# A change to a kernel

A Trainium2 kernel in raw Bass. Each change is traced through the code before it is run; then its result is given, and at the end why.

## The inputs

From the reference program:

~~~python
D_MODEL = 1024
BATCH = 1
SEQ = 256
DEPTH = 1
D_MIX = 2 * D_MODEL
ATTN_WIDTH = D_MIX // 2
SB_HEAD_DIM = 64
SB_HEADS = ATTN_WIDTH // SB_HEAD_DIM
SB_BLOCK = 128
SSD_WIDTH = D_MIX - ATTN_WIDTH
SSD_HEAD_DIM = 64
SSD_HEADS = SSD_WIDTH // SSD_HEAD_DIM
SSD_GROUPS = 2
SSD_STATE = 128
SSD_CONV_K = 4
SSD_CHUNK = 128
SSD_CONV_CH = SSD_WIDTH + 2 * SSD_GROUPS * SSD_STATE
IN_SPLITS = (ATTN_WIDTH, ATTN_WIDTH, ATTN_WIDTH, SSD_WIDTH, SSD_WIDTH,
             SSD_GROUPS * SSD_STATE, SSD_GROUPS * SSD_STATE, SSD_HEADS)
D_IN = sum(IN_SPLITS)
MEM_LEN = 256
XA_HEADS = 4
XA_HEAD_DIM = D_MODEL // XA_HEADS
D_FF = 2816
EPS = 1e-6
D_CONV = 512
CONV_GROUPS = 8
CONV_WIDTH = 3
HG_HEADS = 4
HG_KD = 128
HG_VD = 128
D_HG = HG_HEADS * HG_KD
D_MIX_2 = D_CONV + D_HG
D_IN_2 = 3 * D_CONV + 4 * D_HG
CHUNK = 32
PEER_HEADS = 8
N_KEYS = 128
N_EXPERTS = N_KEYS * N_KEYS
D_QUERY = 256
HALF_Q = D_QUERY // 2
PEER_TOPK = 16
TOKEN_BLOCK = 128
_drawn_inputs = setup_inputs
def setup_inputs(seed=0):
    out = dict(first_inputs(seed))
    for name, value in second_inputs(seed + 1).items():
        if name != "x":
            out[name + "_2"] = value
    return out
def setup_inputs(seed=0):
    import zlib
    import numpy as np
    out = dict(_drawn_inputs(seed))
    spreads = {}
    factors = {'ffn1_post_g': 3.427,
     'conv_b': 2.771,
     'ssd_norm_g': 3.692,
     'attn_norm_g': 3.743,
     'mix_post_g': 2.876,
     'xa_pre_g': 3.299,
     'xa_post_g': 3.294,
     'ffn2_pre_g': 11.729,
     'ffn2_post_g': 20.773,
     'norm_mix_2': 3.147,
     'conv_gain_2': 45.72,
     'hg_lb_logits_2': 8.0,
     'hg_gain_2': 22.562,
     'norm_ffn_2': 31.027,
     'norm_f_2': 7.709}
    for name, (base, spread) in spreads.items():
        noise = np.random.default_rng([zlib.crc32(name.encode()), seed]).standard_normal(out[name].shape)
        drawn = base * np.exp(spread * noise) if base else spread * noise
        out[name] = __import__('jax').numpy.asarray(drawn.astype(out[name].dtype))
    for name, factor in factors.items():
        out[name] = (out[name] * factor).astype(out[name].dtype)
    return out
~~~

## The kernel

This version passes the check below. Parts that the changes do not touch are left out, as marked.

~~~python
from contextlib import ExitStack
import numpy as np
import concourse.bass as bass
from concourse import mybir
F32 = mybir.dt.float32
F32R = mybir.dt.float32r
U32 = mybir.dt.uint32
BF16 = mybir.dt.bfloat16
F16 = mybir.dt.float16
ACT = mybir.ActivationFunctionType
ALU = mybir.AluOpType
AX_X = mybir.AxisListType.X
P = 128
SEQ = 256
TT = SEQ // P
D = 1024
KT = D // P
D_FF = 2816
FFN_PANELS = D_FF // 256
FFN_KT = D_FF // P
EPS = 1e-6
BLK = 1024
SLOTS = 4
# ... lines 24 to 42 left out
N_COLS = 157
EXPERT_BLOCKS = 128
TURN = 4
STEP0 = 64
FIRST_GATED = STEP0 + 2
STEPS = EXPERT_BLOCKS - STEP0
GROUP = 4
GROUPS = SEQ // GROUP
HG_CHUNK = 32
XN_OK = {k: 2 * sum(j not in (0, 6) for j in range(k)) for k in range(9)}
GATE_SCALE = 2.0 ** 14
TAIL = 4
# ... lines 55 to 57 left out
        self.engine, self.semaphore, self.count = engine, semaphore, 0
        self.dyn, self.scale = None, 1
# ... lines 60 to 64 left out
        self.dyn, self.scale, self.began = dyn, each, self.count
    def leave(self, times):
        assert self.count - self.began == self.scale
        self.count, self.dyn, self.scale = self.began + times * self.scale, None, 1
def at(static, dyn=None, scale=1):
    return static if dyn is None else dyn * scale + static
def build(nc, stream, w_dt, cols, small_row, rows, x, mem, keys, out):
# ... lines 72 to 74 left out
    def sb(name, shape, kb, dt=F32):
        return nc.alloc_sbuf_tensor_at(name, shape, dt, offset=B0 + int(kb * KB))
    def sem(name):
        return ctx.enter_context(nc.semaphore(name))
    PS = ctx.enter_context(nc.psum_tensor("ps", [P, 4096], F32))
    PAIR = [PS[:, 0:1024], PS[:, 1024:2048]]
    ACC = PS[:, 2048:4096].rearrange("p (t n) -> p t n", t=TT)
    XT_PS = PS[:, 0:2048].rearrange("p (k t) -> p k t", k=KT)
    ACC_LO = PS[:, 0:2048].rearrange("p (t n) -> p t n", t=TT)
    RING = sb("ring", [P, SLOTS, BLK], 0)
    WH = sb("w_high", [P, SLOTS, BLK], 16, F32R)
    WL = sb("w_low", [P, SLOTS, BLK], 32, F32R)
# ... lines 87 to 91 left out
    IDENT = sb("ident", [P, P], 64)
    H = sb("h", [P, TT, D], 65)
    XN = sb("xn", [P, TT, D], 73)
    TMP = sb("tmp", [P, TT, D], 81)
    ROWG = sb("row_gain", [P, D], 89)
    COLS = sb("cols", [P, N_COLS], 93)
    STAT = sb("stat", [P, 64], 93.75)
# ... lines 99 to 101 left out
    HTH = sb("hT_high", [P, FFN_KT, SEQ], 113, F32R)
    HTL = sb("hT_low", [P, FFN_KT, SEQ], 135, F32R)
    SG = sb("silu_gate", [P, 2, TT, 256], 157)
    HN = sb("hidden", [P, 2, TT, 256], 161)
    MEM = sb("mem_sb", [P, TT, D], 165)
# ... lines 107 to 111 left out
    BEFORE = sb("before", [P, P], 95.5)
# ... lines 113 to 167 left out
    IOTA = sb("iota", [P, P], 207)
# ... lines 169 to 175 left out
    ROUTE = sb("route", [P, TT, 4, 128], 74.5)
    GSUM = sb("gate_sum", [P, TT, 8], 64.5)
# ... lines 178 to 184 stand in the diff
    IOTA16 = sb("iota_16", [P, P, 2], 73.5, F16)
    GATE_LOW = sb("gate_low", [P, SEQ], 78.5, F16)
    GELU = sb("gelu_out", [P, 2, SEQ], 75.5)
    GE = sb("expert_w", [P, EXPERT_BLOCKS, SEQ], 79)
    WTH = sb("expert_w_high", [P, 4, SEQ], 48, F32R)
    WTL = sb("expert_w_low", [P, 4, SEQ], 52, F32R)
# ... lines 191 to 193 left out
    SUM = sb("last_sum", [P, TT, D], 173)
# ... lines 195 to 216 left out
    def mixer_dst(n, dyn):
        return R[:, n, :] if dyn is None else R[:, bass.ds(dyn + n, 1), :].rearrange("p a n -> p (a n)")
# ... lines 219 to 224 stand in the diff
    def kv_dst(n):
        kv = XAK[:, 4 * n:4 * n + 4, :] if n < 2 else XAV[:, n - 2, :, :]
        return kv.rearrange("p a b -> p (a b)")
    def gate_of(tt):
        return ROUTE[:, tt, 3, :].rearrange("p (h k) -> p h k", h=8)
# ... lines 230 to 237 stand in the diff
    out_done = sem("out_done")
# ... lines 239 to 244 stand in the diff
    ht_high, ht_low = sem("hT_high_done"), sem("hT_low_done")
    prms_ok, acc0_done = sem("post_rms_ok"), sem("result_tile0_done")
# ... lines 247 to 271 left out
    kept, kept_back, last_added = sem("residual_kept"), sem("residual_back"), sem("last_sum_done")
    ks_ps, ks_sb, hot_one, hot_ok, hot_used = (
        sem("key_scores_psum"), sem("key_scores_copied"), sem("hot_one"), sem("hot_ok"), sem("hot_used"))
    gd_ok, gexp_ok, route_ok, rt_ps, rt_ok = (sem("gate_diff"), sem("gate_exp"), sem("route_ok"), sem("routeT_psum"),
                                              sem("routeT_ok"))
    gate16_ok, gate_high_ok, low1_ok = sem("gate_16_ok"), sem("gate_high_ok"), sem("gate_low_at_key1_ok")
    one1_ok, key1_ok, key2_ok, g_ps = sem("one_at_key1_ok"), sem("gate_at_key1_ok"), sem("one_at_key2_ok"), sem("gates_psum")
# ... lines 279 to 284 left out
    yz_ok, z_silu, y_done = sem("yz_ok"), sem("z_silu"), sem("y_done")
    block = ctx.enter_context(nc.Block())
# ... lines 287 to 294 stand in the diff
        for n in range(2, SLOTS):
            sp.dma_start(RING[:, n, :], stream[n]).then_inc(loaded[n], 16)
        sp.dma_start(MEM[:], mem.rearrange("(t p) d -> p t d", p=P)).then_inc(mem_in, 16)
        sp.dma_start(WDT[:], w_dt).then_inc(small_in, 16)
        sp.dma_start(SMALL[:], small_row[0].partition_broadcast(P)).then_inc(small_in, 16)
        def load(n, dyn=None):
            sp.wait_ge(w_split, at(n - SLOTS + 1, dyn))
            src = stream[n] if dyn is None else stream[bass.ds(dyn + n, 1)].rearrange("a p c -> (a p) c")
            sp.dma_start(RING[:, n % SLOTS, :], src).then_inc(loaded[n % SLOTS], 16)
# ... lines 304 to 306 left out
        sp.wait_ge(final_ok, 1)
        sp.dma_start(out[0:P, :], RESULT[:, 0, :]).then_inc(out_done, 16)
        sp.wait_ge(final_ok, 2)
        sp.dma_start(out[P:SEQ, 0:512], RESULT[:, 1, 0:512]).then_inc(out_done, 16)
        sp.wait_ge(right_final, 1)
        sp.dma_start(out[P:SEQ, 512:1024], RESULT[:, 1, 512:1024]).then_inc(out_done, 16)
        sp.wait_ge(out_done, 48)
    @block.gpsimd
    def _(pool):
        pool.memset(IDENT[:], 0.0).then_inc(ident_zero, 1)
# ... lines 317 to 328 left out
        pool.wait_ge(loaded[SLOTS - 1], 16)
        pool.dma_start(ROWG[:], rows[0].partition_broadcast(P)).then_inc(row_in, 16)
        def row_gain(k):
            pool.wait_ge(h_done, 2 * k)
            pool.dma_start(ROWG[:], rows[k].partition_broadcast(P)).then_inc(row_in, 16)
# ... lines 334 to 336 left out
        def ssd():
            pool.wait_ge(dt_d, 3)
            pool.wait_ge(conv_done, 12)
            def adt(tt):
                pool.tensor_tensor(AU[:], SS[:, 12, tt * 16:tt * 16 + 16].unsqueeze(2).to_broadcast([P, 16, P]),
                                   UPTO[:].unsqueeze(1).to_broadcast([P, 16, P]), ALU.mult).then_inc(au_ok, 1)
# ... lines 343 to 390 left out
        pool.wait_ge(gelu_ok, EXPERT_BLOCKS)
        pool.dma_start(LAST_GAIN[:], rows[4].partition_broadcast(P)).then_inc(row_in, 16)
        pool.wait_ge(weighed, GROUPS)
        pool.wait_ge(kept, 16)
        pool.dma_start(H[:], KEPT.rearrange("(t p) d -> p t d", p=P)).then_inc(kept_back, 16)
    @block.scalar
    def _(act):
        chain = Chain(act, act_chain)
        def split(n0, count, dyn=None):
            for n in range(n0, n0 + count):
                act.wait_ge(loaded[n % SLOTS], at(16 * (n // SLOTS + 1), dyn, 16 // SLOTS))
                if dyn is not None or n >= SLOTS:
                    act.wait_ge(w_used, at(n - SLOTS + 1, dyn))
                act.activation(WH[:, n % SLOTS, :], RING[:, n % SLOTS, :], ACT.Copy).then_inc(w_high, 1)
# ... lines 405 to 412 left out
        def pre_square(k, src, tt, groups=1, log=False):
            w, n = D // groups, tt * groups
            for g in range(groups):
                chain(act.activation(XN[:, tt, g * w:g * w + w], src[:, tt, g * w:g * w + w], ACT.Square,
                                     accum_out=STAT[:, n + g:n + g + 1]))
# ... lines 418 to 425 left out
        def updated_square(k, tt, update):
            act.wait_ge(h_done, update + tt + 1)
# ... lines 428 to 436 stand in the diff
            act.activation(dst(n, dyn)[:, 0:512], pair[:, 0:512], ACT.Copy).then_inc(evac_a, 1)
        def ffn_up(stage, f):
            b, e = BASE[stage], f * FFN_PANELS
            def silu(p, parity, dyn=None):
                act.wait_ge(w_used, at(b + PB * (p + 1), dyn, PB))
                if dyn is not None or e + p >= 2:
                    act.wait_ge(hidden_done, at(e + p - 1, dyn))
                for tt in range(TT):
                    last = act.activation(SG[:, parity, tt, :], PAIR[parity][:, tt * 512:tt * 512 + 256], ACT.Silu,
                                          scale=ROW_FACTOR[:, tt:tt + 1])
                last.then_inc(silu_done, 1)
            def high(p, parity, dyn=None):
                act.wait_ge(ht_ps, at(e + p + 1, dyn))
                act.activation(HTH[:, bass.ds(at(2 * p, dyn, 2), 2), :] if dyn is not None
                               else HTH[:, 2 * p:2 * p + 2, :],
                               hidden_psum(p).rearrange("p (k t) -> p k t", k=2),
                               ACT.Copy).then_inc(ht_high, 1)
            split(b + PB, PB)
            act.wait_ge(factor_ok, 2 * f + 2)
            silu(0, 0)
            with act.Fori(0, (FFN_PANELS - 3) // 2) as i:
                for p in (2, 3):
                    split(b + PB * p, PB, i * (2 * PB))
                    silu(p - 1, (p - 1) % 2, i * 2)
                    high(p - 2, p % 2, i * 2)
            p = FFN_PANELS - 1
            split(b + PB * p, PB)
            silu(p - 1, (p - 1) % 2)
            high(p - 2, p % 2)
            split(b + PB * FFN_PANELS, PB)
            silu(p, p % 2)
            high(p - 1, (p - 1) % 2)
            high(p, p % 2)
        def post_square(k, tt, scratch=XN, acc=ACC, eps=STAT[:, EPS_COL:EPS_COL + 1]):
# ... lines 471 to 477 left out
        def plain(stage, panels, dst, after=()):
            b = BASE[stage]
            for n in range(panels):
                split(b + PB * (n + 1), PB)
                evac(stage, dst, n, PAIR[n % 2])
                if n < len(after):
# ... lines 484 to 496 stand in the diff
        pre_square(0, H, 0)
        act.wait_ge(x1_in, 16)
        pre_square(0, H, 1)
        act.wait_ge(small_in, 32)
        act.activation(WDTH[:], WDT[:], ACT.Copy).then_inc(wdt_high, 1)
# ... lines 502 to 655 left out
        for tt in range(TT):
# ... lines 657 to 668 left out
        for bank in range(4):
# ... lines 670 to 759 left out
        def halves(t, half):
            return t[:, 2 * half:2 * half + 2, :]
        b = BASE["w_out_2"] + PB
        for half in range(2):
# ... lines 764 to 766 left out
        for half in range(2):
# ... lines 768 to 772 left out
        for half in range(2):
# ... lines 774 to 787 left out
        act.activation(FACTOR[:], PS[:, 1024:1280], ACT.Copy).then_inc(factor_sb, 1)
        def scaled_highs():
            for half in range(2):
                k4 = slice(4 * half, 4 * half + 4)
                act.wait_ge(xs_scaled, 4 * half + 4)
                act.activation(XTH[:, k4, :], XS[:, k4, :], ACT.Copy).then_inc(xs_high, 1)
        plain("peer_q", 4, mixer_dst, (lambda: None, scaled_highs))
        b, m = BASE["peer_u"], BASE["peer_v"]
        def u_tile(n, dyn=None, slot=None):
# ... lines 797 to 801 left out
        def gate_key1(g, dyn=None):
# ... lines 803 to 809 left out
        for tt in range(TT):
# ... lines 811 to 819 left out
        for tt in range(TT):
# ... lines 821 to 823 left out
        u_tile(STEP0)
        u_tile(STEP0 + 1)
# ... lines 826 to 834 stand in the diff
            gate_key1(s - 1)
        with act.Fori(1, STEPS // 4) as i:
            for q in range(4):
                act.wait_ge(prod_ok, at(q - 3, i * 4))
                u_tile(STEP0 + q, i * 4, GELU[:, q % 2, :])
                gate_key1(q - 1, i * 4)
        def high_half(v, tt):
            t = slice(tt * P, (tt + 1) * P)
            act.activation(WTH[:, v, t], GE[:, v, t], ACT.Copy).then_inc(wt_high, 1)
# ... lines 844 to 849 left out
        def high(v, dyn=None):
            slot = GE[:, v, :] if dyn is None else GE[:, bass.ds(dyn + v, 1), :].rearrange("p a t -> p (a t)")
            act.activation(WTH[:, v % 4, :], slot, ACT.Copy).then_inc(wt_high, 1)
# ... lines 853 to 863 left out
        act.wait_ge(last_added, 1)
        chain(act.activation(MEM[:, 0, :], SUM[:, 0, :], ACT.Square, accum_out=STAT[:, 16:17]))
        act.activation(STAT[:, 18:19], STAT[:, 16:17], ACT.Sqrt, scale=1.0 / D, bias=LAST_EPS[:]).then_inc(prms_ok, 1)
# ... lines 867 to 873 stand in the diff
        act.activation(RESULT[:, 1, 0:512], MEM[:, 1, 0:512], ACT.Copy, scale=STAT[:, 21:22]).then_inc(final_ok, 1)
    @block.vector
    def _(dve):
        chain = Chain(dve, dve_chain)
        def split(n0, count, dyn=None):
            for n in range(n0, n0 + count):
                dve.wait_ge(w_high, at(n + 1, dyn))
                dve.tensor_tensor(WL[:, n % SLOTS, :], RING[:, n % SLOTS, :],
                                  WH[:, n % SLOTS, :].bitcast(F32), ALU.subtract).then_inc(w_split, 1)
# ... lines 883 to 893 left out
        def scaled(k, src, tt, groups=1, log=False):
# ... lines 895 to 903 left out
            dve.wait_ge(rms_ok, 2 * k + tt + 1)
            dve.reciprocal(ROW_FACTOR[:, tt:tt + 1], STAT[:, 4 + tt:5 + tt]).then_inc(factor_ok, 1)
# ... lines 906 to 914 stand in the diff
            dve.wait_ge(w_used, at(BASE[stage] + PB * (n + 1), dyn, PB))
            dve.tensor_copy(dst(n, dyn)[:, 512:1024], pair[:, 512:1024]).then_inc(evac_d, 1)
        def ffn_up(stage, f):
            b, e = BASE[stage], f * FFN_PANELS
            def hidden(p, parity, dyn=None):
                dve.wait_ge(silu_done, at(e + p + 1, dyn))
                if dyn is not None or e + p >= 2:
                    dve.wait_ge(ht_ps, at(e + p - 1, dyn))
                for tt in range(TT):
                    last = dve.scalar_tensor_tensor(HN[:, parity, tt, :], PAIR[parity][:, tt * 512 + 256:tt * 512 + 512],
                                                    ROW_FACTOR[:, tt:tt + 1], SG[:, parity, tt, :], ALU.mult, ALU.mult)
                last.then_inc(hidden_done, 1)
            def low(p, parity, dyn=None):
                dve.wait_ge(ht_high, at(e + p + 1, dyn))
                w = bass.ds(at(2 * p, dyn, 2), 2) if dyn is not None else slice(2 * p, 2 * p + 2)
                dve.tensor_tensor(HTL[:, w, :], hidden_psum(p).rearrange("p (k t) -> p k t", k=2),
                                  HTH[:, w, :].bitcast(F32), ALU.subtract).then_inc(ht_low, 1)
            split(b + PB, PB)
            dve.wait_ge(factor_ok, 2 * f + 2)
            hidden(0, 0)
            with dve.Fori(0, (FFN_PANELS - 3) // 2) as i:
                for p in (2, 3):
                    split(b + PB * p, PB, i * (2 * PB))
                    hidden(p - 1, (p - 1) % 2, i * 2)
                    low(p - 2, p % 2, i * 2)
            p = FFN_PANELS - 1
            split(b + PB * p, PB)
            hidden(p - 1, (p - 1) % 2)
            low(p - 2, p % 2)
            split(b + PB * FFN_PANELS, PB)
            hidden(p, p % 2)
            low(p - 1, (p - 1) % 2)
            low(p, p % 2)
# ... lines 948 to 950 left out
        def post_add(k, tt, factor, acc=ACC):
# ... lines 952 to 955 left out
            dve.scalar_tensor_tensor(H[:, tt, :], TMP[:, tt, :], factor, H[:, tt, :],
                                     ALU.mult, ALU.add).then_inc(h_done, 1)
# ... lines 958 to 960 left out
        def plain(stage, panels, dst, after=()):
            b = BASE[stage]
            for n in range(panels):
                split(b + PB * (n + 1), PB)
                evac(stage, dst, n, PAIR[n % 2])
                if n < len(after):
                    after[n]()
        def kv_evac(n):
            evac(f"kv{n}", lambda *_: kv_dst(n), 0, KV_PAIR[n])
# ... lines 970 to 978 stand in the diff
        dve.wait_ge(small_in, 32)
        dve.wait_ge(wdt_high, 1)
        dve.tensor_tensor(WDTL[:], WDT[:], WDTH[:].bitcast(F32), ALU.subtract).then_inc(wdt_ok, 1)
        ffn_up("ffn1_up", 0)
# ... lines 983 to 1194 left out
        for tt in range(TT):
# ... lines 1196 to 1199 left out
        for tt in range(TT):
# ... lines 1201 to 1211 left out
        for bank in range(4):
# ... lines 1213 to 1309 left out
        for tt in range(TT):
# ... lines 1311 to 1338 left out
        def halves(t, half):
# ... lines 1340 to 1343 left out
        for half in range(2):
            dve.tensor_tensor(halves(Y, half), halves(Y, half), halves(BG, half), ALU.mult).then_inc(c2_d, 1)
        split(b, 1)
        for half in range(2):
# ... lines 1348 to 1352 left out
        for half in range(2):
# ... lines 1354 to 1357 left out
        def add_product(tt, w=slice(0, D)):
# ... lines 1359 to 1420 left out
        for tt in range(TT):
# ... lines 1422 to 1434 left out
            dve.tensor_tensor(gate_of(tt), CTOP[:, tt, :, :], CTOP[:, tt, :, 0:1].to_broadcast([P, 8, 16]),
                              ALU.subtract).then_inc(gd_ok, 1)
            if tt:
                dve.wait_ge(hot_used, 2 * tt)
            for p in range(2):
                dve.tensor_tensor(HOT[:, p, :, :], CDIGF[:, tt, p, :].unsqueeze(2).to_broadcast([P, 128, 16]),
                                  IOTA[:, 0:16].unsqueeze(1).to_broadcast([P, 128, 16]),
                                  ALU.is_equal).then_inc(hot_one, 1)
# ... lines 1443 to 1457 left out
        for tt in range(TT):
            dve.tensor_tensor(gate_of(tt), gate_of(tt),
                              GSUM[:, tt, :].unsqueeze(2).to_broadcast([P, 8, 16]), ALU.mult).then_inc(gate16_ok, 1)
        for tt in range(TT):
            dve.wait_ge(gate16_ok, tt + 1)
            dve.tensor_copy(GATE16[:, tt, :], ROUTE[:, tt, 3, :]).then_inc(gate16_ok, 1)
        for tt in range(TT):
            dve.wait_ge(gate16_ok, tt + 3)
            dve.tensor_copy(ROUTE[:, tt, 2, :], GATE16[:, tt, :]).then_inc(gate_high_ok, 1)
        for tt in range(TT):
            dve.wait_ge(gate_high_ok, tt + 1)
            dve.tensor_tensor(ROUTE[:, tt, 3, :], ROUTE[:, tt, 3, :], ROUTE[:, tt, 2, :],
                              ALU.subtract).then_inc(route_ok, 1)
        def pairs(row, g, dyn):
            t = bass.ds(at(GROUP * g, dyn, GROUP), GROUP)
            return row[:, t].rearrange("p (a b) -> p a b", b=2).unsqueeze(2).to_broadcast([P, GROUP // 2, P, 2])
        def hot1(g, dyn=None):
            if dyn is not None or g >= 1:
                dve.wait_ge(key1_ok, at(g, dyn))
                dve.wait_ge(low1_ok, at(g, dyn))
            dve.tensor_tensor(OAE[:], IOTA16[:].unsqueeze(1).to_broadcast([P, GROUP // 2, P, 2]),
                              pairs(KEY_T[:, 0, :], g, dyn), ALU.is_equal).then_inc(one1_ok, 1)
# ... lines 1480 to 1489 stand in the diff
                dve.wait_ge(g_ps, at(g - 1, dyn))
            dve.tensor_tensor(OAL[:, g % 2, :, :, :], OAE[:], pairs(GATE_LOW, g, dyn), ALU.mult).then_inc(low1_ok, 1)
        def weigh(g, dyn=None, blocks=None):
            dve.wait_ge(g_ps, at(g + 1, dyn))
            if blocks:
                dve.wait_ge(prod_ok, at(g + blocks, dyn))
            w = GE[:, :, bass.ds(at(GROUP * g, dyn, GROUP), GROUP)]
            o = 1024 + g % 2 * 512
            dve.scalar_tensor_tensor(w, PS[:, o:o + 512].rearrange("p (t n) -> p n t", n=P), 1.0 / GATE_SCALE, w,
                                     ALU.mult, ALU.mult).then_inc(weighed, 1)
        def block_weighed(s, dyn=None, late=True):
            dve.wait_ge(gelu_ok, at(STEP0 + s + 1, dyn))
# ... lines 1502 to 1507 left out
        dve.wait_ge(rt_ok, 2)
# ... lines 1509 to 1520 left out
        weigh(0)
        hot2(2)
        hot1(2)
        with dve.Fori(1, STEPS // 4) as i:
# ... lines 1525 to 1534 stand in the diff
        hot2(STEPS - 1)
        def low_half(v, tt):
            t = slice(tt * P, (tt + 1) * P)
            dve.wait_ge(wt_high, 4 * tt + v + 1)
            dve.tensor_tensor(WTL[:, v, t], GE[:, v, t], WTH[:, v, t].bitcast(F32), ALU.subtract).then_inc(wt_low, 1)
        low_half(0, 0)
        low_half(1, 0)
        dve.memset(LAST_EPS[:], EPS).then_inc(eps_ok, 1)
# ... lines 1543 to 1550 left out
        def low(v, dyn=None):
            dve.wait_ge(wt_high, at(v + 5, dyn))
            slot = GE[:, v, :] if dyn is None else GE[:, bass.ds(dyn + v, 1), :].rearrange("p a t -> p (a t)")
            dve.tensor_tensor(WTL[:, v % 4, :], slot, WTH[:, v % 4, :].bitcast(F32), ALU.subtract).then_inc(wt_low, 1)
# ... lines 1555 to 1563 left out
        dve.tensor_tensor(SUM[:, 0, :], ACC[:, 0, :], H[:, 0, :], ALU.add).then_inc(last_added, 1)
        post_inverse(4, 0)
        dve.scalar_tensor_tensor(RESULT[:, 0, :], SUM[:, 0, :], STAT[:, 20:21], LAST_GAIN[:], ALU.mult, ALU.mult
                                 ).then_inc(final_ok, 1)
# ... lines 1568 to 1577 stand in the diff
        dve.scalar_tensor_tensor(RESULT[:, 1, 512:1024], SUM[:, 1, 512:1024], STAT[:, 21:22], LAST_GAIN[:, 512:1024],
                                 ALU.mult, ALU.mult).then_inc(right_final, 1)
    @block.tensor
    def _(pe):
        def product(out, high, low, w_hi, w_lo, start, stop):
            pe.matmul(out, high, w_hi, start=start, stop=False, skip_group_check=True)
            pe.matmul(out, low, w_hi, start=False, stop=False, skip_group_check=True)
            return pe.matmul(out, high, w_lo, start=False, stop=stop, skip_group_check=True)
        def turn_tile(k, tt, kts=range(KT)):
            if k == 0:
                pe.wait_ge(ident_ok, 1)
                pe.wait_ge(x1_in if tt else x_in, 16)
            elif k == 6:
                pe.wait_ge(h_done, 5 + tt)
            elif k == 8 and tt and 0 in kts:
                pe.wait_ge(left_added, 1)
            elif k == 8:
                pe.wait_ge(h_done, 9 + tt)
            else:
                pe.wait_ge(xn_ok, XN_OK[k] + tt + 1)
            rows = H if k in (0, 6, 8) else XN
# ... lines 1599 to 1607 stand in the diff
        def panel_tokens(n0, pair, dyn=None, blocks=range(PB), high=XTH, low=XTL):
            for b in blocks:
                s = (n0 + b) % SLOTS
                pe.wait_ge(w_split, at(n0 + b + 1, dyn))
# ... lines 1612 to 1618 left out
        def panel_features(n0, pair, dyn=None, blocks=range(PB), high=XTH, low=XTL, norm=None):
            for b in blocks:
                s = (n0 + b) % SLOTS
                pe.wait_ge(w_split, at(n0 + b + 1, dyn))
# ... lines 1623 to 1629 left out
        def plain(stage, kinds, norm):
            for n, kind in enumerate(kinds):
                if n >= 2:
                    pe.wait_ge(evac_a, EVAC[stage] + n - 1)
                    pe.wait_ge(evac_d, EVAC[stage] + n - 1)
                if n:
                    (panel_tokens if kind == "t" else panel_features)(BASE[stage] + PB * n, PAIR[n % 2])
                else:
                    panel_features(BASE[stage], PAIR[0], norm=norm)
        def panel_by_tile(b, norm, turn_after):
            for tt in range(TT):
# ... lines 1641 to 1650 stand in the diff
                    if tt:
                        last.then_inc(w_used, 1)
                    elif n == turn_after:
                        turn_tile(norm, 1)
        def ffn_up(stage, f, norm, turn_after):
            b, e = BASE[stage], f * FFN_PANELS
            def up(p, parity, dyn=None):
                if dyn is not None or e + p >= 2:
                    pe.wait_ge(hidden_done, at(e + p - 1, dyn))
                panel_tokens(b + PB * p, PAIR[parity], None if dyn is None else dyn * PB)
            def turn(p, parity, dyn=None):
                pe.wait_ge(hidden_done, at(e + p + 1, dyn))
                if dyn is not None or e + p >= 2:
                    pe.wait_ge(ht_low, at(e + p - 1, dyn))
                for ft in range(2):
                    for tt in range(TT):
                        o = ft * SEQ + tt * P
                        last = pe.transpose(hidden_psum(p)[:, o:o + P], HN[:, parity, tt, ft * P:(ft + 1) * P], IDENT[:])
                last.then_inc(ht_ps, 1)
            if e:
                pe.wait_ge(hidden_done, e - 1)
            panel_by_tile(b, norm, turn_after)
            up(1, 1)
            turn(0, 0)
            with pe.Fori(0, (FFN_PANELS - 3) // 2) as i:
                for p in (2, 3):
                    up(p, p % 2, i * 2)
                    turn(p - 1, (p - 1) % 2, i * 2)
            p = FFN_PANELS - 1
            up(p, p % 2)
            turn(p - 1, (p - 1) % 2)
            pe.wait_ge(ht_low, e + FFN_PANELS - 2)
            down = stage.replace("up", "down")
            rows_product(down, FFN_KT, range(2))
            turn(p, p % 2)
            rows_product(down, FFN_KT, range(2, 6))
            pe.wait_ge(ht_low, e + FFN_PANELS)
        def row_block(stage, kt, tt, high, low, acc, kts):
            n, t = BASE[stage] + kt, slice(tt * P, (tt + 1) * P)
            for half in range(2):
                w = slice(half * 512, half * 512 + 512)
                last = product(acc[:, tt, w], high[:, kt % high.shape[1], t], low[:, kt % high.shape[1], t],
                               WH[:, n % SLOTS, w], WL[:, n % SLOTS, w], kt == 0, kt == kts - 1)
            return last
        def rows_product(stage, kts, part, high=HTH, low=HTL, acc=ACC, norm=None):
            for kt in part:
                pe.wait_ge(w_split, BASE[stage] + kt + 1)
# ... lines 1698 to 1704 stand in the diff
                    pe.wait_ge(halves, 5 + (kt - kts + TAIL) // 2)
# ... lines 1706 to 1711 stand in the diff
            (panel_features if n < 2 else panel_tokens)(BASE[f"kv{n}"], KV_PAIR[n], None, blocks, MTH, MTL)
# ... lines 1713 to 1720 stand in the diff
        turn_tile(1, 1)
        rows_product("ffn1_down", FFN_KT, range(11, FFN_KT - TAIL))
        rows_tail("ffn1_down", FFN_KT)
# ... lines 1724 to 1810 left out
        for kt in range(KT):
# ... lines 1812 to 1817 left out
        for tt in range(TT):
# ... lines 1819 to 1831 left out
        for tt in range(TT):
# ... lines 1833 to 1913 left out
        for tt in range(TT):
# ... lines 1915 to 1920 left out
        for half in range(2):
# ... lines 1922 to 1939 left out
                last.then_inc(xo_ps, 1)
        for kt in range(4):
# ... lines 1942 to 1949 stand in the diff
        turn_tile(7, 0)
        def late(n, blocks=range(PB)):
# ... lines 1952 to 1972 left out
        def chunk_kv(tt):
            for j in range(4 - tt):
                rows = slice(HG_CHUNK * j, HG_CHUNK * (j + 1))
# ... lines 1976 to 1980 left out
        def head_products(tt):
# ... lines 1982 to 1986 left out
            for n in range(max(1, 4 * tt), 4 * tt + 4):
                rows = slice(HG_CHUNK * (n % 4), HG_CHUNK * (n % 4 + 1))
# ... lines 1989 to 2026 left out
        for half in range(2):
# ... lines 2028 to 2032 left out
        for kt in range(4, 8):
# ... lines 2034 to 2037 left out
        for half in range(2):
# ... lines 2039 to 2072 left out
        def u_block(n, dyn=None):
# ... lines 2074 to 2076 left out
            pe.wait_ge(w_split, at(b + n + 1, dyn))
# ... lines 2078 to 2087 left out
        for tt in range(TT):
# ... lines 2089 to 2096 left out
        with pe.Fori(1, STEP0 // 4) as i:
            for n in range(4):
                u_block(n, i * 4)
        u_block(STEP0)
        u_block(STEP0 + 1)
# ... lines 2102 to 2111 stand in the diff
            pe.wait_ge(key2_ok, at(g + 1, dyn))
            pe.wait_ge(low1_ok, at(g + 1, dyn))
            if dyn is not None or g >= 2:
# ... lines 2115 to 2133 stand in the diff
            for half in range(2):
                w = slice(half * 512, half * 512 + 512)
                last = product(ACC[:, tt, w], WTH[:, v % 4, t], WTL[:, v % 4, t], WH[:, v % SLOTS, w], WL[:, v % SLOTS, w],
# ... lines 2137 to 2139 left out
        for v in range(4):
            pe.wait_ge(w_split, m + v + 1)
# ... lines 2142 to 2148 left out
        def v_block(v, dyn=None):
            pe.wait_ge(w_split, at(m + v + 1, dyn))
# ... lines 2151 to 2153 left out
        with pe.Fori(1, EXPERT_BLOCKS // 4 - 1) as i:
            for v in range(4):
                v_block(v, i * 4)
        for v in range(EXPERT_BLOCKS - TAIL, EXPERT_BLOCKS):
            pe.wait_ge(w_split, m + v + 1)
# ... lines 2159 to 2169 stand in the diff
    n = w.shape[1] // 512
    return w.reshape(PB, 2, P, n, 512).transpose(3, 0, 2, 1, 4).reshape(n * PB, P, BLK)
# ... lines 2172 to 2177 left out
def kernel(**inputs):
# ... lines 2179 to 2195 left out
    cols = np.concatenate(
# ... lines 2197 to 2217 left out
~~~

## The check

Each version is built for the chip and then run in the instruction-level simulator with its race detector on. The run must end, and the outputs must be finite and agree with the reference within bounds. A version can fail by a data race, a semaphore race, a deadlock, NaN or inf, wrong values, a read of memory that it has not written, or a refusal by the build. The simulator fills memory that was never written with NaN and refuses most reads of bytes that still belong to an earlier tile.

## Change 1, to the kernel above

~~~diff
--- before.py
+++ after.py
@@ -178,7 +178,7 @@
     GATE16 = sb("gate_high_16", [P, TT, 128], 65, F16)
     OAH = sb("gate_high_at_key1", [P, 2, GROUP, P], 64.5, F16)
     OAL = sb("gate_low_at_key1", [P, 2, GROUP // 2, P, 2], 66.5, F16)
-    OB = sb("one_at_key2", [P, 2, GROUP, P], 68.5, F16)
+    OB = sb("one_at_key2", [P, 2, GROUP // 2, P, 2], 68.5, F16)
     OAE = sb("one_at_key1", [P, GROUP // 2, P, 2], 70.5, F16)
     GATE_HIGH = sb("gate_high", [P, SEQ], 71.5)
     KEY_T = sb("keysT", [P, 2, SEQ], 72.5, F16)
@@ -219,6 +219,13 @@
     def xt_psum(k, tt):
         o = 0 if k == 3 else (0 if k in (1, 5) else 2048) + tt * 1024
         return PS[:, o:o + 1024].rearrange("p (k t) -> p k t", k=KT)
+    def by_pairs(k, tt):
+        return k in (0, 6) and tt == 0
+    def xt_tile(k, tt, kt):
+        if by_pairs(k, tt):
+            o = 1024 + kt // 2 * 512 + kt % 2 * P
+            return PS[:, o:o + P]
+        return xt_psum(k, tt)[:, kt, :]
     def hidden_psum(p):
         o = 1024 + (p - 9) * 512 if p >= FFN_PANELS - 2 else 2048 + p % 2 * 512
         return PS[:, o:o + 512]
@@ -230,8 +237,10 @@
     def by_head(t, k):
         return t[:, k % 2, :].rearrange("p (h n) -> p h n", h=2)
     loaded = [sem(f"loaded{i}") for i in range(SLOTS)]
+    first_in, first_high, first_low = sem("first_half_loaded"), sem("first_half_high"), sem("first_half_split")
     w_high, w_split, w_used = sem("w_high_done"), sem("w_split_done"), sem("w_used")
     const_in, x_in, x1_in, mem_in, row_in = sem("const_in"), sem("x_in"), sem("x1_in"), sem("mem_in"), sem("row_in")
+    middle_done, middle_ok = sem("last_middle_done"), sem("last_middle_ok")
     x_right_in, left_done, right_done, left_square, left_ok, left_gained = (
         sem("x_right_in"), sem("last_left_done"), sem("last_right_done"), sem("last_left_square"), sem("last_left_ok"),
         sem("last_left_gained"))
@@ -239,6 +248,7 @@
     ident_zero, ident_ok = sem("ident_zero"), sem("ident_ok")
     act_chain, dve_chain = sem("act_chain"), sem("dve_chain")
     eps_ok, rms_ok, xn_ok, factor_ok = sem("eps_ok"), sem("rms_ok"), sem("xn_ok"), sem("row_factor_ok")
+    xt_pair = sem("xT_psum_first_pairs")
     xt_ps, xt_high, xt_low = sem("xT_psum"), sem("xT_high_done"), sem("xT_low_done")
     evac_a, evac_d = sem("evac_act"), sem("evac_dve")
     silu_done, hidden_done, ht_ps = sem("silu_done"), sem("hidden_done"), sem("hT_psum")
@@ -287,8 +297,8 @@
     @block.sync
     def _(sp):
         sp.dma_start(H[:, 0, 0:512], x[0:P, 0:512]).then_inc(x_in, 16)
-        sp.dma_start(COLS[:], cols).then_inc(const_in, 16)
-        sp.dma_start(RING[:, 0, :], stream[0]).then_inc(loaded[0], 16)
+        sp.dma_start(RING[:, 0, 0:512], stream[0][:, 0:512]).then_inc(first_in, 16)
+        sp.dma_start(RING[:, 0, 512:1024], stream[0][:, 512:1024]).then_inc(loaded[0], 16)
         sp.dma_start(H[:, 0, 512:1024], x[0:P, 512:1024]).then_inc(x_right_in, 16)
         sp.dma_start(RING[:, 1, :], stream[1]).then_inc(loaded[1], 16)
         sp.dma_start(H[:, 1, :], x[P:SEQ, :]).then_inc(x1_in, 16)
@@ -428,9 +438,12 @@
             pre_square(k, H, tt)
         def highs(k, gain, tt, high=XTH, kts=range(KT)):
             for kt in kts:
-                if kt % 4 == 0:
+                if by_pairs(k, tt) and kt < 4:
+                    if kt % 2 == 0:
+                        act.wait_ge(xt_pair, k // 3 + kt // 2 + 1)
+                elif kt % 4 == 0:
                     act.wait_ge(xt_ps, 4 * k + 2 * tt + kt // 4 + 1)
-                act.activation(high[:, kt, tt * P:(tt + 1) * P], xt_psum(k, tt)[:, kt, :], ACT.Copy,
+                act.activation(high[:, kt, tt * P:(tt + 1) * P], xt_tile(k, tt, kt), ACT.Copy,
                                scale=COLS[:, GAIN_COL[gain] + kt:GAIN_COL[gain] + kt + 1]).then_inc(xt_high, 1)
         def evac(stage, dst, n, pair, dyn=None):
             act.wait_ge(w_used, at(BASE[stage] + PB * (n + 1), dyn, PB))
@@ -484,13 +497,18 @@
                     after[n]()
         def kv_evac(n):
             evac(f"kv{n}", lambda *_: kv_dst(n), 0, KV_PAIR[n])
+        act.dma_start(COLS[:], cols).then_inc(const_in, 16)
         act.preload_act_table_set("sqrt_and_others")
         act.wait_ge(eps_ok, 1)
         act.wait_ge(const_in, 16)
         highs(0, "ffn1", 0, kts=range(0, 4))
-        split(0, 1)
+        act.wait_ge(first_in, 16)
+        act.activation(WH[:, 0, 0:512], RING[:, 0, 0:512], ACT.Copy).then_inc(first_high, 1)
+        act.wait_ge(loaded[0], 16)
+        act.activation(WH[:, 0, 512:1024], RING[:, 0, 512:1024], ACT.Copy).then_inc(w_high, 1)
+        split(1, 1)
         highs(0, "ffn1", 0, kts=range(4, 8))
-        split(1, 3)
+        split(2, 2)
         highs(0, "ffn1", 1)
         act.wait_ge(x_in, 16)
         act.wait_ge(x_right_in, 16)
@@ -826,9 +844,10 @@
         for tt in range(TT):
             act.wait_ge(rt_ps, tt + 1)
             t = slice(tt * P, (tt + 1) * P)
-            act.activation(KEY_T[:, :, t], PS[:, 1024:1280].rearrange("p (a n) -> p a n", a=2), ACT.Copy)
-            act.activation(GATE_HIGH[:, t], PS[:, 1280:1408], ACT.Copy)
-            act.activation(GATE_LOW[:, t], PS[:, 1408:1536], ACT.Copy).then_inc(rt_ok, 1)
+            o = 1024 + tt * 512
+            act.activation(KEY_T[:, :, t], PS[:, o:o + 256].rearrange("p (a n) -> p a n", a=2), ACT.Copy)
+            act.activation(GATE_HIGH[:, t], PS[:, o + 256:o + 384], ACT.Copy)
+            act.activation(GATE_LOW[:, t], PS[:, o + 384:o + 512], ACT.Copy).then_inc(rt_ok, 1)
         gate_key1(0)
         for s in (2, 3):
             u_tile(STEP0 + s, slot=GELU[:, s % 2, :])
@@ -867,7 +886,9 @@
         act.wait_ge(last_added, 2)
         act.activation(MEM[:, 1, 0:512], SUM[:, 1, 0:512], ACT.Square, accum_out=STAT[:, 22:23]).then_inc(left_square, 1)
         act.wait_ge(last_added, 3)
-        chain(act.activation(MEM[:, 1, 512:1024], SUM[:, 1, 512:1024], ACT.Square, accum_out=STAT[:, 17:18]))
+        act.activation(MEM[:, 1, 512:768], SUM[:, 1, 512:768], ACT.Square, accum_out=STAT[:, 24:25]).then_inc(left_square, 1)
+        act.wait_ge(last_added, 4)
+        chain(act.activation(MEM[:, 1, 768:1024], SUM[:, 1, 768:1024], ACT.Square, accum_out=STAT[:, 17:18]))
         act.wait_ge(left_ok, 1)
         act.activation(STAT[:, 19:20], STAT[:, 17:18], ACT.Sqrt, scale=1.0 / D, bias=STAT[:, 23:24]).then_inc(prms_ok, 1)
         act.wait_ge(left_gained, 2)
@@ -906,9 +927,12 @@
         def lows(k, gain, tt, high=XTH, low=XTL, kts=range(KT)):
             t = slice(tt * P, (tt + 1) * P)
             for kt in kts:
-                if kt % 4 == 0:
+                if by_pairs(k, tt):
+                    if kt % 2 == 0:
+                        dve.wait_ge(xt_high, 16 * k + 8 * tt + kt + 2)
+                elif kt % 4 == 0:
                     dve.wait_ge(xt_high, 16 * k + 8 * tt + kt + 4)
-                dve.scalar_tensor_tensor(low[:, kt, t], xt_psum(k, tt)[:, kt, :],
+                dve.scalar_tensor_tensor(low[:, kt, t], xt_tile(k, tt, kt),
                                          COLS[:, GAIN_COL[gain] + kt:GAIN_COL[gain] + kt + 1],
                                          high[:, kt, t].bitcast(F32), ALU.mult, ALU.subtract).then_inc(xt_low, 1)
         def evac(stage, dst, n, pair, dyn=None):
@@ -970,9 +994,13 @@
         dve.memset(STAT[:, EPS_COL:EPS_COL + 1], EPS).then_inc(eps_ok, 1)
         dve.wait_ge(const_in, 16)
         lows(0, "ffn1", 0, kts=range(0, 4))
-        split(0, 1)
+        for half, high, low in ((0, first_high, first_low), (1, w_high, w_split)):
+            w = slice(half * 512, half * 512 + 512)
+            dve.wait_ge(high, 1)
+            dve.tensor_tensor(WL[:, 0, w], RING[:, 0, w], WH[:, 0, w].bitcast(F32), ALU.subtract).then_inc(low, 1)
+        split(1, 1)
         lows(0, "ffn1", 0, kts=range(4, 8))
-        split(1, 3)
+        split(2, 2)
         lows(0, "ffn1", 1)
         row_factor(0, 0)
         row_factor(0, 1)
@@ -1480,10 +1508,8 @@
         def hot2(g, dyn=None):
             if dyn is not None or g >= 2:
                 dve.wait_ge(g_ps, at(g - 1, dyn))
-            t = bass.ds(at(GROUP * g, dyn, GROUP), GROUP)
-            dve.tensor_tensor(OB[:, g % 2, :, :], IOTA[:].unsqueeze(1).to_broadcast([P, GROUP, P]),
-                              KEY_T[:, 1, t].unsqueeze(2).to_broadcast([P, GROUP, P]),
-                              ALU.is_equal).then_inc(key2_ok, 1)
+            dve.tensor_tensor(OB[:, g % 2, :, :, :], IOTA16[:].unsqueeze(1).to_broadcast([P, GROUP // 2, P, 2]),
+                              pairs(KEY_T[:, 1, :], g, dyn), ALU.is_equal).then_inc(key2_ok, 1)
         def low1(g, dyn=None):
             dve.wait_ge(one1_ok, at(g + 1, dyn))
             if dyn is not None or g >= 2:
@@ -1525,10 +1551,16 @@
             for q in range(4):
                 block_weighed(q - 1, i * 4)
                 low1(q - 2, i * 4)
-                weigh(q - 3, i * 4, 1)
-                hot2(q - 1, i * 4)
-                split(b + STEP0 + 3 + q, 1, i * 4)
-                hot1(q - 1, i * 4)
+                if q % 2:
+                    split(b + STEP0 + 3 + q, 1, i * 4)
+                    hot1(q - 1, i * 4)
+                    weigh(q - 3, i * 4, 1)
+                    hot2(q - 1, i * 4)
+                else:
+                    weigh(q - 3, i * 4, 1)
+                    hot2(q - 1, i * 4)
+                    split(b + STEP0 + 3 + q, 1, i * 4)
+                    hot1(q - 1, i * 4)
         block_weighed(STEPS - 1)
         low1(STEPS - 2)
         split(m + 3, 1)
@@ -1568,10 +1600,17 @@
         dve.wait_ge(left_done, 1)
         dve.tensor_tensor(SUM[:, 1, 0:512], ACC[:, 1, 0:512], H[:, 1, 0:512], ALU.add).then_inc(last_added, 1)
         dve.wait_ge(left_square, 1)
-        dve.tensor_scalar(STAT[:, 23:24], STAT[:, 22:23], 1.0 / D, EPS, ALU.mult, ALU.add).then_inc(left_ok, 1)
+        dve.tensor_scalar(STAT[:, 23:24], STAT[:, 22:23], 1.0 / D, EPS, ALU.mult, ALU.add).then_inc(middle_ok, 1)
         dve.tensor_tensor(MEM[:, 1, 0:512], SUM[:, 1, 0:512], LAST_GAIN[:, 0:512], ALU.mult).then_inc(left_gained, 1)
+        dve.wait_ge(middle_done, 1)
+        dve.tensor_tensor(SUM[:, 1, 512:1024], ACC[:, 1, 512:1024], H[:, 1, 512:1024], ALU.add).then_inc(last_added, 1)
+        dve.wait_ge(left_square, 2)
+        dve.wait_ge(middle_ok, 1)
+        dve.scalar_tensor_tensor(STAT[:, 23:24], STAT[:, 24:25], 1.0 / D, STAT[:, 23:24], ALU.mult, ALU.add
+                                 ).then_inc(left_ok, 1)
         dve.wait_ge(right_done, 1)
-        dve.tensor_tensor(SUM[:, 1, 512:1024], ACC[:, 1, 512:1024], H[:, 1, 512:1024], ALU.add).then_inc(last_added, 1)
+        dve.wait_ge(last_added, 3)
+        dve.tensor_tensor(SUM[:, 1, 768:1024], PS[:, 0:256], SUM[:, 1, 768:1024], ALU.add).then_inc(last_added, 1)
         dve.wait_ge(prms_ok, 10)
         dve.reciprocal(STAT[:, 21:22], STAT[:, 19:20]).then_inc(left_gained, 1)
         dve.wait_ge(left_gained, 2)
@@ -1599,9 +1638,11 @@
             for kt in kts:
                 if k == 0 and tt == 0 and kt == 4:
                     pe.wait_ge(x_right_in, 16)
-                last = pe.transpose(xt_psum(k, tt)[:, kt, :], rows[:, tt, kt * P:(kt + 1) * P], IDENT[:])
-                if kt % 4 == 3:
-                    last.then_inc(xt_ps, 1)
+                last = pe.transpose(xt_tile(k, tt, kt), rows[:, tt, kt * P:(kt + 1) * P], IDENT[:])
+                if by_pairs(k, tt) and kt in (1, 3):
+                    last.then_inc(xt_pair, 1)
+                elif kt % 4 == 3:
+                    last.then_inc(xt_ps, 2 if by_pairs(k, tt) else 1)
         def turned(k, tt, kts):
             if k is not None:
                 pe.wait_ge(xt_low, 16 * k + 8 * tt + kts)
@@ -1641,10 +1682,14 @@
                 t = slice(tt * P, (tt + 1) * P)
                 for n in range(PB):
                     s = (b + n) % SLOTS
-                    if tt == 0:
+                    if tt == 0 and b + n:
                         pe.wait_ge(w_split, b + n + 1)
                     turned(norm, tt, 2 * n + 2)
                     for kt in (2 * n, 2 * n + 1):
+                        if tt == 0 and b + n == 0:
+                            pe.wait_ge((first_low, w_split)[kt], 1)
+                            if kt:
+                                turn_tile(0, 0, range(4, 8))
                         w = slice((kt % 2) * 512, (kt % 2) * 512 + 512)
                         last = product(PAIR[0][:, tt * 512:(tt + 1) * 512], XTH[:, kt, t], XTL[:, kt, t],
                                        WH[:, s, w], WL[:, s, w], kt == 0, kt == KT - 1)
@@ -1698,7 +1743,7 @@
                 turned(norm, 1, kt % KT + 1)
                 row_block(stage, kt, 0, high, low, acc, kts)
                 row_block(stage, kt, 1, high, low, acc, kts).then_inc(w_used, 1)
-        def rows_tail(stage, kts, high=HTH, low=HTL, acc=ACC, halves=None):
+        def rows_tail(stage, kts, high=HTH, low=HTL, acc=ACC, halves=None, turn=None):
             for kt in range(kts - TAIL, kts):
                 pe.wait_ge(w_split, BASE[stage] + kt + 1)
                 if halves:
@@ -1706,6 +1751,8 @@
                 last = row_block(stage, kt, 0, high, low, acc, kts)
             last.then_inc(acc0_done, 1)
             for kt in range(kts - TAIL, kts):
+                if turn is not None and kt == kts - 1:
+                    turn_tile(turn, 0)
                 row_block(stage, kt, 1, high, low, acc, kts).then_inc(w_used, 1)
         pe.wait_ge(ident_ok, 1)
         def kv_panel(n, blocks=range(PB)):
@@ -1713,8 +1760,8 @@
         def kv_out(n):
             pe.wait_ge(evac_a, EVAC[f"kv{n}"] + 1)
             pe.wait_ge(evac_d, EVAC[f"kv{n}"] + 1)
-        turn_tile(0, 0)
-        ffn_up("ffn1_up", 0, 0, 0)
+        turn_tile(0, 0, range(0, 4))
+        ffn_up("ffn1_up", 0, 0, 1)
         rows_product("ffn1_down", FFN_KT, range(6, 9))
         turn_tile(1, 0)
         rows_product("ffn1_down", FFN_KT, range(9, 11))
@@ -1942,8 +1989,7 @@
             pe.wait_ge(xo_low, kt // 2 + 1)
             rows_product("xa_o", 8, range(kt, kt + 1))
         pe.wait_ge(xo_low, 4)
-        rows_tail("xa_o", 8)
-        turn_tile(6, 0)
+        rows_tail("xa_o", 8, turn=6)
         ffn_up("ffn2_up", 1, 6, 2)
         rows_product("ffn2_down", FFN_KT, range(6, FFN_KT - TAIL))
         rows_tail("ffn2_down", FFN_KT)
@@ -2102,10 +2148,9 @@
         for tt in range(TT):
             pe.wait_ge(route_ok, tt + 1)
             pe.wait_ge(hot_used, 2 * tt + 2)
-            if tt:
-                pe.wait_ge(rt_ok, tt)
             for a in range(4):
-                last = pe.transpose(PS[:, 1024 + a * P:1152 + a * P], ROUTE[:, tt, a, :], IDENT[:])
+                o = 1024 + tt * 512 + a * P
+                last = pe.transpose(PS[:, o:o + P], ROUTE[:, tt, a, :], IDENT[:])
             last.then_inc(rt_ps, 1)
         def gates(g, dyn=None):
             pe.wait_ge(key1_ok, at(g + 1, dyn))
@@ -2115,19 +2160,21 @@
                 pe.wait_ge(weighed, at(g - 1, dyn))
             for j in range(GROUP):
                 o = 1024 + g % 2 * 512 + j * P
-                pe.matmul(PS[:, o:o + P], OB[:, g % 2, j, :], OAH[:, g % 2, j, :], start=True, stop=False)
-                last = pe.matmul(PS[:, o:o + P], OB[:, g % 2, j, :], OAL[:, g % 2, j // 2, :, j % 2],
+                pe.matmul(PS[:, o:o + P], OB[:, g % 2, j // 2, :, j % 2], OAH[:, g % 2, j, :], start=True, stop=False)
+                last = pe.matmul(PS[:, o:o + P], OB[:, g % 2, j // 2, :, j % 2], OAL[:, g % 2, j // 2, :, j % 2],
                                  start=False, stop=True)
             last.then_inc(g_ps, 1)
         for s in (2, 3):
             u_block(STEP0 + s)
-            if s == 2:
-                pe.wait_ge(rt_ok, 2)
-            gates(s - 2)
+        pe.wait_ge(rt_ok, 2)
+        gates(0)
+        gates(1)
         with pe.Fori(1, STEPS // 4) as i:
             for q in range(4):
                 u_block(STEP0 + q, i * 4)
-                gates(q - 2, i * 4)
+                if q % 2:
+                    gates(q - 3, i * 4)
+                    gates(q - 2, i * 4)
         gates(STEPS - 2)
         def v_half(v, tt, end=False, first=False):
             t = slice(tt * P, (tt + 1) * P)
@@ -2159,11 +2206,12 @@
             pe.wait_ge(wt_low, v + 5)
             last = v_half(v, 0, v == EXPERT_BLOCKS - 1)
         last.then_inc(acc0_done, 1)
-        for half, done in enumerate((left_done, right_done)):
-            w = slice(half * 512, half * 512 + 512)
+        for piece, w, done in ((ACC[:, 1, 0:512], slice(0, 512), left_done), (ACC[:, 1, 512:768], slice(512, 768), middle_done),
+                               (PS[:, 0:256], slice(768, 1024), right_done)):
             for v in range(EXPERT_BLOCKS - TAIL, EXPERT_BLOCKS):
-                last = product(ACC[:, 1, w], WTH[:, v % 4, P:SEQ], WTL[:, v % 4, P:SEQ], WH[:, v % SLOTS, w],
-                               WL[:, v % SLOTS, w], False, v == EXPERT_BLOCKS - 1)
+                last = product(piece, WTH[:, v % 4, P:SEQ], WTL[:, v % 4, P:SEQ], WH[:, v % SLOTS, w],
+                               WL[:, v % SLOTS, w], done is right_done and v == EXPERT_BLOCKS - TAIL,
+                               v == EXPERT_BLOCKS - 1)
             last.then_inc(done, 1)
     ctx.close()
 def panels(w):
~~~

### Trace

1. The hunks, in order.
- `OB`: paired shape, still 2048 bytes.
- `by_pairs`, `xt_tile`: for k in (0, 6), tile 0, kt pairs go to PS column 1024 + 512·(kt//2), banks 2 to 5.
- New semaphores `first_in`, `first_high`, `first_low`, `middle_done`, `middle_ok`, `xt_pair`.
- SP: `RING[:, 0]` loads in halves; the `COLS` load moves to ACT.
- ACT `highs`, first split, route copies (bank 2 + tt), last squares (`STAT[:, 24:25]`).
- DVE `lows`, first split, `hot2`, gate loop order, last sums.
- PE `turn_tile`, `panel_by_tile`, `rows_tail(turn=6)`, route transposes, `gates` order, three tail pieces.

2. Counts of `xt_pair` and `xt_ps`. For k=0, kt 1 and 3 raise `xt_pair` to 1 and 2; ACT waits `k // 3 + kt // 2 + 1` = 1, 2. For k=6 it reaches 3, 4, and ACT waits 3, 4. At kt=7 `xt_ps` rises by 2, so each tile's total is unchanged. ACT at kt=4 waits `4k + 0 + 1 + 1` = 2 and 26, met by that double increment.

3. Banks in the first turn. Pairs lie in banks 2, 3, 4, 5. DVE waits `xt_high` ≥ kt+2, so ACT has finished that bank. PE writes banks 4, 5 only after `w_split` 1, so after ACT and DVE have read 2, 3; the products write `PAIR[0]`, banks 0, 1. Tile 1 of k=0 sits at 3072, banks 6, 7. `up(1, 1)` writes banks 2, 3 after `turned(norm, 0, 8)`, and `hidden_psum(0)` in bank 4 follows `hidden_done`. These are ordered.

4. Start-up order. PE: kt=0 needs `xt_low` ≥ 2 and `first_low`; kt=1 needs `w_split` ≥ 1, then turns kt 4 to 7. ACT: highs 0–3, two half copies, `split(1, 1)`, highs 4–7 (waits `xt_ps` 2). DVE gives `w_split` 1 before `lows` 4–7, so PE's turn is not blocked. n=2 needs `w_split` 3 from `split(2, 2)`, which follows highs 4–7 and precedes `highs(0, "ffn1", 1)`; `turn_tile(0, 1)` is issued after n=1. No cycle forms. `w_high`, `w_split` and `loaded[0]` each still rise once for block 0. The reload of slot 0 waits `w_split` ≥ 1; DVE's read of the left half carries `first_low` and stands before the right half on the FIFO queue. `COLS` readers keep `wait_ge(const_in, 16)`.

5. `turn_tile(6, 0)` moved before the last tile-1 `row_block`. It waits `h_done` ≥ 5, which rests on `acc0_done`, already incremented. Banks 4, 5 are `ACC[:, 0]`, the place `xt_psum(6, 0)` already used, freed by that wait; tile 1 accumulates in banks 6, 7, so its bits are untouched. Banks 2, 3 are new for k=6; their last readers (the `xo_low` stage) are left out. ACT's order around `post_square` is left out as well.

6. Route transposes. tt=1 now writes bank 3, columns 1536–2047, while ACT reads bank 2, so `rt_ok` is not needed between them. Earlier readers of bank 3 and the banks of `u_block` are in left-out lines. `gates(0)` and `gates(1)` follow `pe.wait_ge(rt_ok, 2)`.

7. `hot2` and `gates`. `OB[p, s, a, n, b]` = (n == key of token 2a+b); `gates` reads `[j // 2, :, j % 2]`, token j, all 128 n. It is a stationary operand with column step 2, fp16, in SBUF. `IOTA16` is already read by `hot1` under the same broadcast. Reuse of `OB[:, g % 2]` keeps `g_ps` ≥ g−1.

8. Gate loop, possible cycle? Trip i=1. PE: u68, u69, gates 2, gates 3, u70, u71, gates 4, 5. DVE q=0: block_weighed(3), low1(2), weigh(1), hot2(3), split 71, hot1(3). q=1: block_weighed(4) needs `gelu_ok` 69 (u68), low1(3) needs `g_ps` 2, split 72, hot1(4) needs `key1_ok` 4, given by ACT after u_tile 68. weigh(2) needs `g_ps` 3. Gates 2 needs u69 issued, `key1_ok` 3, `key2_ok` 3, `low1_ok` 3, `weighed` 1, all earlier. Gates 3 needs `low1_ok` 4, `key2_ok` 4, `weighed` 2, and `key1_ok` 4, all earlier. q=2: block_weighed(5) needs u69; low1(4) needs `g_ps` 3; weigh(3) needs `g_ps` 4. u70 needs `w_split` for block 70, done before the loop. u72 needs split 72 (q=1). The last trip, i=15, ends with gates 60, 61, then `gates(62)`, as before. The waits inside `u_block` and `gate_key1` are left out; the printed ones close no cycle.

9. Tail values. The earlier blocks accumulate all of `ACC[:, 1]`. Left adds the four tail blocks in bank 6; middle adds them in columns 512–767 of bank 7 with start False. Right starts a fresh group in bank 0 (`start` true at v=124) holding only the tail. DVE adds `ACC[:, 1, 512:1024]` + H after `middle_done`, then `PS[:, 0:256]` into 768–1023. The sum is complete. Bank 0's last ACT reader is, if any, a `u_tile`, long before `wt_low`. Statistics: `STAT[23]` = left/D + EPS, then + middle/D, and Sqrt adds right/D. `last_added` reaches 2, 3, 4; ACT waits 2, 3, 4. `left_square` 1, 2 and `middle_ok`, `left_ok` match.

10. Tail overlaps on `SUM`. After `last_added` 3 ACT reads 512–767; DVE writes 768–1023 after `left_square` 2 and `last_added` 3. ACT reads 768–1023 after 4. `STAT[:, 24:25]` is written by ACT before `left_square` 2.

11. Tail overlap on `MEM`: is the gained product overwritten? ACT's left square writes `MEM[:, 1, 0:512]`, DVE overwrites it after `left_square` 1; the new squares write 512–1023 only. The final ACT copy waits `left_gained` 2. DVE reads bank 6 after `left_done` while PE writes bank 7, and bank 7 after `middle_done` while PE writes bank 0. The Trainium skill (PSUM — Partial Sum Buffer) makes one bank and quadrant the unit of collision, and the banks differ each time.

12. Same-engine neighbours. The second write of `STAT[:, 23:24]` reads the first behind `middle_ok`; the in-place add on `SUM` waits `last_added` 3. In the odd-q order `hot1` rewrites `OAE` behind `low1_ok` ≥ g, and `split` and `weigh` carry their own waits.

13. Weighing. No printed line yields a certain fault. The riskiest new access in view is the transpose of route tile 1 with its wait removed, closed by `o = 1024 + tt * 512 + a * P`; next is the k=6 turn into banks 4, 5, closed by `pe.wait_ge(h_done, 5 + tt)`. Remaining doubt lies in left-out readers of banks 2 and 3 and in the hidden waits of `u_block`. The forecast is a pass.

Verdict before the run: it passes the check (chance of passing: 66 in 100).

### Result

The version passed the check.

## Why change 1 passed

A near version failed with a data race:

~~~text
PsumBankConflict: PSUM bank conflict (core 0): DVE READ(ps) and the earlier PE WRITE(ps) both use PSUM bank 7, partitions 0-31, and nothing orders them: the earlier instruction is PE instruction #10058 and engine DVE is only synchronized with PE instructions through #10046.
Prior Instruction I-10134 :  PE Matmult out=[dt.float32@ps_set+3840:[[4096, 128], [1, 256]]] in=[dt.float32r@w_low_51_set+3840:[[4096, 128], [1, 256]], dt.float32r@expert_w_high_137_set+896:[[1024, 128], [1, 128]]] start_tensor_calc=False stop_tensor_calc=True tile_size=(128, 128) tile_position=(0, 0)  update:S[last_right_done]++1
[cut]
~~~

From that version to this one:

~~~diff
--- before.py
+++ after.py
@@ -1604,5 +1604,5 @@
         dve.tensor_tensor(MEM[:, 1, 0:512], SUM[:, 1, 0:512], LAST_GAIN[:, 0:512], ALU.mult).then_inc(left_gained, 1)
         dve.wait_ge(middle_done, 1)
-        dve.tensor_tensor(SUM[:, 1, 512:768], ACC[:, 1, 512:768], H[:, 1, 512:768], ALU.add).then_inc(last_added, 1)
+        dve.tensor_tensor(SUM[:, 1, 512:1024], ACC[:, 1, 512:1024], H[:, 1, 512:1024], ALU.add).then_inc(last_added, 1)
         dve.wait_ge(left_square, 2)
         dve.wait_ge(middle_ok, 1)
@@ -1610,5 +1610,6 @@
                                  ).then_inc(left_ok, 1)
         dve.wait_ge(right_done, 1)
-        dve.tensor_tensor(SUM[:, 1, 768:1024], ACC[:, 1, 768:1024], H[:, 1, 768:1024], ALU.add).then_inc(last_added, 1)
+        dve.wait_ge(last_added, 3)
+        dve.tensor_tensor(SUM[:, 1, 768:1024], PS[:, 0:256], SUM[:, 1, 768:1024], ALU.add).then_inc(last_added, 1)
         dve.wait_ge(prms_ok, 10)
         dve.reciprocal(STAT[:, 21:22], STAT[:, 19:20]).then_inc(left_gained, 1)
@@ -2206,8 +2207,10 @@
             last = v_half(v, 0, v == EXPERT_BLOCKS - 1)
         last.then_inc(acc0_done, 1)
-        for w, done in ((slice(0, 512), left_done), (slice(512, 768), middle_done), (slice(768, 1024), right_done)):
+        for piece, w, done in ((ACC[:, 1, 0:512], slice(0, 512), left_done), (ACC[:, 1, 512:768], slice(512, 768), middle_done),
+                               (PS[:, 0:256], slice(768, 1024), right_done)):
             for v in range(EXPERT_BLOCKS - TAIL, EXPERT_BLOCKS):
-                last = product(ACC[:, 1, w], WTH[:, v % 4, P:SEQ], WTL[:, v % 4, P:SEQ], WH[:, v % SLOTS, w],
-                               WL[:, v % SLOTS, w], False, v == EXPERT_BLOCKS - 1)
+                last = product(piece, WTH[:, v % 4, P:SEQ], WTL[:, v % 4, P:SEQ], WH[:, v % SLOTS, w],
+                               WL[:, v % SLOTS, w], done is right_done and v == EXPERT_BLOCKS - TAIL,
+                               v == EXPERT_BLOCKS - 1)
             last.then_inc(done, 1)
     ctx.close()
~~~

The tail of tile 1 was the weakest place. Splitting the right half into a middle and a right piece puts two 256-column pieces in bank 7: `ACC[:, 1, 512:1024]` is PS columns 3584 to 4095. The rule comes from the Trainium skill (PSUM — Partial Sum Buffer): two engines on one bank and quadrant collide even at different columns. The message applies the same rule.

In the near version the right piece went to `ACC[:, 1, w]`. The message shows it: I-10134 writes `ps_set+3840`, 256 columns, and increments `last_right_done`. The DVE reader is not printed; the count below identifies it as the add on `ACC[:, 1, 512:768]` behind `dve.wait_ge(middle_done, 1)`. The gap from #10046 to #10058 is 12 instructions, 4 blocks × 3 matmuls.

This version sends the right piece to `(PS[:, 0:256], slice(768, 1024), right_done)`, bank 0, so PE writes nothing more into bank 7 after `middle_done`. The start flag at `v == EXPERT_BLOCKS - TAIL` opens a fresh group there. DVE reads bank 7 once, columns 512 to 1023, which keeps the earlier blocks' sum, then adds bank 0 behind `right_done` and `last_added` 3. Before change 1 the whole of bank 7 was read only after `right_done`. On a chip the near version could raise the collision error (not run).

The trace in hindsight. The forecast was right. Steps 11 and 9 decided it: bank 7 is read after `middle_done` while PE writes bank 0, and the fresh group completes the sum. Step 13 ranked the route transpose riskiest and omitted the tail, where the near version failed.

Steps 5 and 6 left the readers of banks 2 and 3 to left-out lines. Step 8 rested on unseen waits in `u_block`, `gate_key1` and the DVE lines before the loop. Step 9's "if any, a `u_tile`" was a guess. The pass settles these doubts for the simulator only; the chip is not run.

To carry over. When a matmul output is split into pieces so that an engine can read one early, work out each piece's bank (fp32 column // 512) and check that PE writes no later piece into the bank being read. If a piece moves to another bank, check its start flag and that the earlier partial sum is still added.
